# A change to a kernel

A Trainium2 kernel in raw Bass. Each change is traced through the code before it is run; then its result is given, and at the end why.

## The inputs

From the reference program:

~~~python
D_MODEL = 2048
BATCH = 1
SEQ = 256
DEPTH = 1
DEC_BATCH = 8
DEC_SEQ = 4
PAST_LEN = 2048
PAGE_SIZE = 128
HG_HEADS = 16
HG_DK = 128
HG_DV = 128
HG_CHUNK = 32
GDN_QK_HEADS = 16
GDN_V_HEADS = 32
GDN_DK = 128
GDN_DV = 128
GDN_CHUNK = 64
CONV_W = 4
D_FF = 4 * D_MODEL
NORM_EPS = 1e-6
HG_W = HG_HEADS * HG_DK
HG_VW = HG_HEADS * HG_DV
GDN_QK_W = GDN_QK_HEADS * GDN_DK
GDN_V_W = GDN_V_HEADS * GDN_DV
CONV_CH = 2 * GDN_QK_W + GDN_V_W
GDN_SCALE = GDN_DK ** -0.5
IN_SPLITS = (HG_W, HG_W, HG_VW, HG_VW, GDN_QK_W, GDN_QK_W, GDN_V_W, GDN_V_W, GDN_V_HEADS, GDN_V_HEADS, D_MODEL, D_MODEL)
N_IN = 4 * HG_W + 2 * GDN_QK_W + 2 * GDN_V_W + 2 * GDN_V_HEADS + 2 * D_MODEL
kernel_name = "hybrid_hgrn2_gdn_decoder_step"
_drawn_inputs = setup_inputs
def setup_inputs(seed: int = 0) -> dict:
    key = jax.random.key(seed)
    ks = jax.random.split(key, 24)
    f32 = jnp.float32
    def nrm(k, shape, scale):
        return jax.random.normal(k, shape, f32) * scale
    dt = jnp.exp(jax.random.uniform(ks[14], (DEPTH, GDN_V_HEADS), f32, math.log(1e-3), math.log(1e-1)))
    return {
        "x_prompt": nrm(ks[0], (BATCH, SEQ, D_MODEL), 1.0),
        "x_sample": nrm(ks[1], (DEC_BATCH, DEC_SEQ, D_MODEL), 1.0),
        "state_hgrn": nrm(ks[2], (DEPTH, DEC_BATCH, HG_HEADS, HG_DK, HG_DV), 0.5),
        "state_gdn": nrm(ks[3], (DEPTH, DEC_BATCH, GDN_V_HEADS, GDN_DK, GDN_DV), 0.1),
        "cache_conv": nrm(ks[4], (DEPTH, DEC_BATCH, CONV_W - 1, CONV_CH), 1.0),
        "c_prompt": nrm(ks[5], (BATCH, D_MODEL), 1.0),
        "c_sample": nrm(ks[6], (DEC_BATCH, D_MODEL), 1.0),
        "lb_logits": nrm(ks[7], (DEPTH + 1, HG_W), 0.1),
        "w_ada": nrm(ks[8], (DEPTH, D_MODEL, 6 * D_MODEL), 0.5 * D_MODEL ** -0.5),
        "b_ada": nrm(ks[9], (DEPTH, 6 * D_MODEL), 0.02),
        "norm_g": 1.0 + nrm(ks[10], (DEPTH, 4, D_MODEL), 0.02),
        "w_in": nrm(ks[11], (DEPTH, D_MODEL, N_IN), D_MODEL ** -0.5),
        "conv_w": nrm(ks[12], (DEPTH, CONV_W, CONV_CH), CONV_W ** -0.5),
        "A_log": jnp.log(jax.random.uniform(ks[13], (DEPTH, GDN_V_HEADS), f32, 1.0, 16.0)),
        "dt_bias": dt + jnp.log(-jnp.expm1(-dt)),
        "hg_norm_g": 1.0 + nrm(ks[15], (DEPTH, HG_DV), 0.02),
        "gdn_norm_g": 1.0 + nrm(ks[16], (DEPTH, GDN_DV), 0.02),
        "w_out_hg": nrm(ks[17], (DEPTH, HG_VW, D_MODEL), HG_VW ** -0.5),
        "w_out_gdn": nrm(ks[18], (DEPTH, GDN_V_W, D_MODEL), GDN_V_W ** -0.5),
        "w_o": nrm(ks[19], (DEPTH, D_MODEL, D_MODEL), D_MODEL ** -0.5),
        "w_up": nrm(ks[20], (DEPTH, D_MODEL, D_FF), D_MODEL ** -0.5),
        "w_down": nrm(ks[21], (DEPTH, D_FF, D_MODEL), D_FF ** -0.5),
    }
def setup_inputs(seed=0):
    import zlib
    import numpy as np
    out = dict(_drawn_inputs(seed))
    spreads = {}
    factors = {}
    for name, (base, spread) in spreads.items():
        noise = np.random.default_rng([zlib.crc32(name.encode()), seed]).standard_normal(out[name].shape)
        drawn = base * np.exp(spread * noise) if base else spread * noise
        out[name] = jnp.asarray(drawn.astype(out[name].dtype))
    for name, factor in factors.items():
        out[name] = (out[name] * factor).astype(out[name].dtype)
    return out
~~~

## The kernel

This version passes the check below. Parts that the changes do not touch are left out, as marked.

~~~python
from contextlib import ExitStack
import concourse.bass as bass
from concourse import mybir
F32 = mybir.dt.float32
F32R = mybir.dt.float32r
ALU = mybir.AluOpType
ACT = mybir.ActivationFunctionType
TABLE_SET = "natural_log_exp_and_others"
P = 128
RAW = 8
SPLIT = 4
PK = 4
# ... lines 13 to 57 left out
def hybrid_layer(nc, x_prompt, x_sample, state_hgrn, state_gdn, cache_conv, c_prompt, c_sample, lb_logits,
# ... lines 59 to 61 left out
    TP, D = x_prompt.shape[1:]
    NB, TS = x_sample.shape[:2]
    NS = NB * TS
    T = TP + NS
    KT = D // P
    HH = state_hgrn.shape[2]
    GH = state_gdn.shape[2]
    GJ = GH // 2
    HC, GC = 32, 64
# ... lines 71 to 112 left out
    with ExitStack() as ctx:
        def scoped(stack):
            def sb(name, shape, dt=F32):
                return stack.enter_context(nc.sbuf_tensor(name, shape, dt))
            return sb
        sb = scoped(ctx)
        sg = {n: ctx.enter_context(nc.semaphore(n)) for n in SIGNALS}
# ... lines 120 to 133 left out
        ident = sb("ident", [P, P])
        ones = sb("ones", [P, P])
        smask = sb("smask", [NS, NS])
        cm4 = sb("cm4", [NS, NB])
        cm64 = sb("cm64", [P, 2])
        m_incl = sb("m_incl", [P, P])
        m_str = sb("m_str", [P, P])
        m_str_s = sb("m_str_s", [NS, NS])
        levm = sb("levm", [P, LEV, P])
# ... lines 143 to 149 stand in the diff
            reset = sb("reset", [P, T])
            cm32 = sb("cm32", [P, P // HC])
            lbt = sb("lbt", [P, HH, 2])
            with ExitStack() as part:
                sb = scoped(part)
# ... lines 155 to 171 left out
            with ExitStack() as part:
# ... lines 173 to 180 left out
                htoks = sb("h_toks", [P, 2, P])
                hAT = sb("h_AT", [P, T])
# ... lines 183 to 188 left out
        UW = 3 + TP + NB * (3 + TS)
        CW = UW - 3
        with ExitStack() as part:
            sb = scoped(part)
            gU = sb("g_U", [P, 4, UW])
            gca = sb("g_ca", [P, UW])
# ... lines 195 to 207 stand in the diff
            gkT = sb("g_kT", [P, T])
            gqpT = sb("g_qpT", [P, 2, TP])
            gGR = sb("g_GR", [P, 2, 2, 2, P])
            gGRs = sb("g_GRs", [NS, 2, 2, NS])
            gA = sb("g_A", [P, 4, P])
            gAs = sb("g_As", [NS, 2, NS])
            glev = sb("g_lev", [P, 2, 4, P])
            glevs = sb("g_levs", [NS, 2, 2, NS])
# ... lines 216 to 241 stand in the diff
            sb = scoped(part)
# ... lines 243 to 255 left out
        acc = [ctx.enter_context(nc.psum_tensor(f"acc{i}", [P, 512], F32)) for i in range(2)]
        R = {b: ctx.enter_context(nc.psum_tensor(f"bank{b}", [P, 512], F32)) for b in range(2, 8)}
# ... lines 258 to 273 left out
        def _(sp):
# ... lines 275 to 293 left out
            def slab(at, k, weights, row, col):
                for h in range(2):
# ... lines 296 to 303 left out
                    sp.dma_start(raw[:, s:s + 2].rearrange("p a k c -> p (a k) c"),
                                 weights[:, bass.ds(k0, 8) if not isinstance(k0, int) else slice(k0, k0 + 8),
                                         bass.ds(col, P)]).then_inc(raw_in[s // 2], 16)
# ... lines 307 to 348 left out
            def store_y(n):
                for k in range(2):
                    sp.wait_ge(sg["y_out"], 2 * n + k + 1)
                    col = bass.ds(n * (2 * P) + k * P, P)
                    sp.dma_start(y_prompt[0].rearrange("(a p) d -> p a d", p=P)[:, :, col], ytok[:, k, 0:2, :]).then_inc(sg["y_stored"], 16)
                    sp.dma_start(y_sample.rearrange("b t d -> (b t) d")[:, col], ytok[0:NS, k, 2, :]).then_inc(sg["y_stored"], 16)
# ... lines 355 to 360 left out
            sp.wait_ge(sg["g_tail_stored"], 96 * GJ)
# ... lines 362 to 365 left out
        def _(pe):
            mm, turn = nc.tensor.matmul, nc.tensor.transpose
# ... lines 368 to 373 left out
            turn(R[3][:, P:2 * P], crow[:, 1, :], ident[:, :]).then_inc(sg["c_turned"], 1)
# ... lines 375 to 402 left out
            for j in range(KT):
# ... lines 404 to 407 left out
                turn(bank[:, TP:T], xs[:, j * P:(j + 1) * P], ident[0:NS, 0:NS]).then_inc(sg["x_turned"], 1)
# ... lines 409 to 428 left out
            for a in range(3):
                rows_ = P if a < 2 else NS
# ... lines 431 to 441 left out
            def hgrn_steps(s, n):
                if s == 0:
# ... lines 444 to 454 left out
                    mm(R[4][0:NS, TP:T], hX[:, 1, TP:T], hX[:, 0, TP:T], start=True, stop=True).then_inc(sg["h_turned"], 1)
# ... lines 456 to 465 left out
                if s == 15:
# ... lines 467 to 469 left out
                    pe.wait_ge(sg["h_t1"], n)
# ... lines 471 to 477 stand in the diff
                    for b in range(NB):
                        last = mm(R[7][:, TP + b * TS:TP + (b + 1) * TS], hS0[:, b, :], hX[:, 2, TP + b * TS:TP + (b + 1) * TS],
                                  start=False, stop=(b == NB - 1), skip_group_check=True)
# ... lines 481 to 501 left out
            def delta_first(s, j):
                if s == 4:
# ... lines 504 to 510 stand in the diff
                    pe.wait_ge(sg["g_tail"], j + 1)
# ... lines 512 to 522 left out
            def delta_second(s, n, halos):
                if s == 0:
                    pe.wait_ge(sg["g_tokqk"], EARLIER + n + 1)
                    pe.wait_ge(sg["g_ors"], n)
                    for bank, src in ((R[7], lambda a: gtq[:, a]), (R[4], lambda a: gtk[:, a]),
                                      (R[6], lambda a: gqp[:, a, 0]), (R[5], lambda a: gqp[:, a, 1])):
                        if bank is R[6]:
                            pe.wait_ge(sg["g_qp"], n + 1)
# ... lines 531 to 539 stand in the diff
                    for a in range(2):
                        if a == 1:
# ... lines 542 to 544 left out
                    mm(R[5][0:NS, 0:64], smask[:, :], gGRs[:, 0].rearrange("p e s -> p (e s)"), start=True, stop=True)
                    mm(R[5][0:NS, 64:128], m_str_s[:, :], gGRs[:, 1].rearrange("p e s -> p (e s)"), start=True,
                       stop=True).then_inc(sg["g_d"], 1)
                if s == 3:
# ... lines 549 to 556 left out
                    mm(R[5][0:NS, 160:192], gkT[:, TP:T], gqT[:, TP:T], start=True, stop=True).then_inc(sg["g_kk"], 1)
# ... lines 558 to 564 left out
                if s in PU:
# ... lines 566 to 570 left out
                        pe.wait_ge(sg["g_unew"], 5 * n + l - 1)
                    for p in range(4):
# ... lines 573 to 579 stand in the diff
                    pe.wait_ge(sg["g_pucp"], 5 * n + l)
                    if l == 1:
# ... lines 582 to 587 left out
                    if l < 5:
                        for p in range(4):
                            last = mm(R[6][:, p * P:(p + 1) * P], gPU[:, p, :], gT[:, p, :], start=True, stop=True)
# ... lines 591 to 594 left out
                if s == 12:
                    pe.wait_ge(sg["g_unew"], 5 * n + 1)
# ... lines 597 to 605 stand in the diff
                    pe.wait_ge(sg["g_s0"], 32 * (n + 1))
                    for e in range(2):
                        for b in range(NB):
# ... lines 609 to 611 left out
                if s == 16:
                    pe.wait_ge(sg["g_vt"], EARLIER + n + 1)
                    for e in range(2):
                        last = turn(R[5][0:NS, e * P:(e + 1) * P], guTs[:, e, :], ident[:, :])
                    last.then_inc(sg["g_vtt"], 1)
                if s in (20, 24):
                    e = (s - 20) // 4
                    pe.wait_ge(sg["g_vx"], 2 * n + e + 1)
                    pe.wait_ge(sg["g_qws"], n + 1)
# ... lines 621 to 627 stand in the diff
                    pe.wait_ge(sg["g_unew"], 5 * n + 5)
                    pe.wait_ge(sg["g_tnew"], 4 * n + 4)
                    for p in range(4):
                        mm(R[3][:, p * P:(p + 1) * P], gbek[:, p // 2, p % 2, :], gUi[:, p, :], start=True, stop=True)
                    for p in range(4):
                        bank = (R[2], R[6])[p // 2]
                        last = mm(bank[:, (p % 2) * P:(p % 2 + 1) * P], gUi[:, p, :], gbv[:, p // 2, p % 2, :], start=(p % 2 == 0),
                                  stop=False, skip_group_check=True)
                    last.then_inc(sg["g_w"], 1)
                if s in DS:
                    c = DS.index(s)
# ... lines 639 to 657 stand in the diff
                    pe.wait_ge(sg["g_attn"], n + 1)
                    pe.wait_ge(sg["g_st"], 4 * n + 3)
                    pe.wait_ge(sg["g_vt"], EARLIER + n + 1)
                    for e in range(2):
                        bank = (R[7], R[4])[e]
                        for a in range(2):
                            mm(bank[:, a * P:(a + 1) * P], gvn[:, a, e, :], gat[:, a, e, :], start=(a == 0), stop=False, skip_group_check=True)
# ... lines 665 to 708 left out
            for j in range(KT):
# ... lines 710 to 712 left out
                turn(R[3 + j % 2][:, TP:T], xin[0:NS, 2, j * P:(j + 1) * P], ident[0:NS, 0:NS]).then_inc(sg["w_xturned"], 1)
# ... lines 714 to 725 left out
            def result_turn(n):
                for k in range(2):
# ... lines 728 to 731 left out
                    turn(R[3 + k][0:NS, 2 * P:3 * P], tu[:, k, TP:T], ident[:, :]).then_inc(sg["y_turned"], 1)
            repeat(pe, result_turn, KT // 2)
        def sample_of(ap, width):
            return ap[..., TAIL:UW].rearrange("p (b s) -> p b s", s=3 + TS) if ap.ndim == 2 else \
                ap[:, :, TAIL:UW].rearrange("p c (b s) -> p c b s", s=3 + TS)
        @block.scalar
        def _(act):
# ... lines 739 to 747 left out
            for a in range(2):
                f(xjunk[:, :], xtok[:, a, :], ACT.Square, accum_out=xss[:, 0, a:a + 1]).then_inc(sg["pro_act"], 1)
                act.wait_ge(sg["pro_act"], a + 1)
            f(xjunk[0:NS, :], xs[:, :], ACT.Square, accum_out=xss[0:NS, 0, 2:3]).then_inc(sg["pro_act"], 1)
# ... lines 752 to 755 left out
            def ada(n):
                for k in range(2):
# ... lines 758 to 760 left out
                    f(modrow[:, k, :], acc[k][0:NC, :], ACT.Copy).then_inc(sg["ada_rows"], 1)
            repeat(act, ada, ADA_BLOCKS // 2)
            for j in range(KT):
                act.wait_ge(sg["a_tmp"], j + 1)
                f(ahi[:, j, :], atmp[:, j % 2, :], ACT.Copy).then_inc(sg["a_hi"], 1)
# ... lines 766 to 797 left out
            def hgrn_own(at, s, i):
# ... lines 799 to 822 left out
                if s == 24:
                    slab_done(at, 2)
                    act.wait_ge(sg["h_turned"], i)
                    f(hi_[:, :], acc[at.bank(2)][:, 0:T], ACT.Copy).then_inc(sg[f"acc_free{at.bank(2)}"], 1)
# ... lines 827 to 831 left out
            def hgrn_prev(s, n):
                if s == 1:
# ... lines 834 to 836 left out
                    f(htoks[0:NS, :, :], R[3][0:NS, 0:2 * P].rearrange("p (k d) -> p k d", d=P), ACT.Copy).then_inc(sg["h_tok"], 1)
                if s == 17:
                    act.wait_ge(sg["h_o"], n + 1)
                    act.wait_ge(sg["h_ss"], n)
                    f(hsq[:, :], R[7][:, 0:T], ACT.Square).then_inc(sg["h_sq"], 1)
# ... lines 842 to 847 left out
                if s == 23:
                    act.wait_ge(sg["h_out"], n + 1)
                    f(ohi[:, n, :] if isinstance(n, int) else ohi[:, bass.ds(n, 1), :].squeeze(1), hof[:, :], ACT.Copy).then_inc(sg["h_ohi"], 1)
# ... lines 851 to 884 left out
            def delta_own(at, s, j):
                if s in (8, 16, 24, 32):
# ... lines 887 to 889 left out
                    src = acc[at.bank(k)]
                    f(gU[:, k, 3:3 + TP], src[:, 0:TP], ACT.Copy)
                    f(sample_of(gU[:, k, :], TS)[:, :, 3:], src[:, TP:T].rearrange("p (b t) -> p b t", t=TS),
                      ACT.Copy).then_inc(sg[f"acc_free{at.bank(k)}"], 1)
# ... lines 894 to 901 left out
                if s == 43:
                    act.wait_ge(sg["g_turned"], j + 1)
# ... lines 904 to 910 stand in the diff
                    act.wait_ge(sg["g_ssln"], EARLIER + j + 1)
                    f(gss[:, 2], gss[:, 1], ACT.Exp, scale=-0.5).then_inc(sg["g_rs"], 1)
                    act.wait_ge(sg["g_tail_turned"], j + 1)
                    act.wait_ge(sg["g_tail_stored"], 96 * j)
                    f(gto[:, :, :], R[6][0:27, :].rearrange("p (k d) -> p k d", d=P), ACT.Copy).then_inc(sg["g_tail_out"], 1)
# ... lines 916 to 935 left out
            def delta_prev(s, n, slot):
                if s == 0:
                    act.wait_ge(sg["g_qk_turned"], n + 1)
                    f(gqT[:, :], R[7][:, 0:T], ACT.Copy)
                    f(gkT[:, :], R[4][:, 0:T], ACT.Copy).then_inc(sg["g_qkt"], 1)
# ... lines 941 to 945 left out
                if s == 2:
# ... lines 947 to 949 left out
                    f(gGRs[:, :].rearrange("p k e s -> p (k e s)"), R[5][0:NS, 0:128], ACT.Exp).then_inc(sg["g_ex"], 1)
# ... lines 951 to 959 left out
                if s == 12:
                    act.wait_ge(sg["g_uts"], EARLIER + n + 1)
                    f(gQW[:, :, :, 1, :], R[7][:, 0:2 * NS].rearrange("p (e b t) -> p e b t", e=2, t=TS), ACT.Copy,
                      scale=-1.0).then_inc(sg["g_qw"], 1)
                if s == 14:
                    act.wait_ge(sg["g_sw"], n + 1)
                    act.wait_ge(sg["g_oadd"], EARLIER + n)
# ... lines 967 to 973 stand in the diff
                if s in VN:
                    c = VN.index(s)
                    act.wait_ge(sg["g_ws"], 3 * n + c)
                    a, r0 = c // 2, GC * (c % 2)
                    f(gvn[r0:r0 + GC, a], (R[2], R[6])[a][r0:r0 + GC, 0:2 * P].rearrange("p (e v) -> p e v", v=P),
                      ACT.Copy).then_inc(sg["g_vn"], 1)
                if s == 42:
# ... lines 981 to 986 left out
                    f(gn1[:, :, :], go[:, :, :], ACT.Square).then_inc(sg["g_osq"], 1)
# ... lines 988 to 994 left out
                if s == 47:
                    act.wait_ge(sg["g_out"], EARLIER + n + 1)
                    f(ohi[:, bass.ds(2 * slot, 2), :] if not isinstance(slot, int) else ohi[:, 2 * slot:2 * slot + 2, :],
                      gn2[:, :, :], ACT.Copy).then_inc(sg["g_ohi"], 1)
# ... lines 999 to 1008 left out
            def first_half(at, n):
                for k in range(2):
# ... lines 1011 to 1013 left out
                    f(pb[:, k, :], acc[at.bank(k)][:, 0:T], ACT.Copy).then_inc(sg[f"acc_free{at.bank(k)}"], 1)
# ... lines 1015 to 1023 left out
            def both(at, n):
                for k in range(2):
                    slab_hi(at, k)
                    act.wait_ge(sg["t_s3"], 2 * n + k + 1)
                    f(mhi[:, bass.ds(2 * n + k, 1), :].squeeze(1), tt[:, k, :], ACT.Copy).then_inc(sg["m_hi"], 1)
# ... lines 1029 to 1031 left out
            def mixed(at, n):
                for k in range(2):
# ... lines 1034 to 1037 left out
                    f(tt[:, k, :], acc[at.bank(k)][:, 0:T], ACT.Square).then_inc(sg[f"acc_free{at.bank(k)}"], 1)
# ... lines 1039 to 1046 left out
            def residual_squares(n):
                for k in range(2):
                    act.wait_ge(sg["w_h"], 2 * n + k + 1)
                    act.wait_ge(sg["w_sum"], KT + 2 * n)
                    f(tt[:, k, :], block_of(res, n, k), ACT.Square).then_inc(sg["w_hsq"], 1)
            repeat(act, residual_squares, KT // 2)
            norm(2)
            with act.Fori(0, KT // 2) as n:
                for k in range(2):
                    act.wait_ge(sg["b_tmp"], EARLIER + 2 * n + k + 1)
                    f(block_of(ahi, n, k), tin[:, k, 1, :], ACT.Copy).then_inc(sg["b_hi"], 1)
            def up(g):
                with act.Fori(0, KT // 2) as n:
                    at = At(S_FF, n + g * KT, 2)
                    for k in range(2):
# ... lines 1062 to 1066 left out
                        f(block_of(ohi, n, k), tu[:, k, :], ACT.Copy).then_inc(sg["f_hi"], 1)
# ... lines 1068 to 1073 left out
            with act.Fori(0, KT // 2) as n:
                at = At(S_FF, n + FG * KT - KT // 2, 2)
                for k in range(2):
# ... lines 1077 to 1079 left out
                    f(tt[:, k, :], block_of(mix, n, k), ACT.Square).then_inc(sg["w_hsq"], 1)
            norm(3)
            def result_out(n):
                for k in range(2):
# ... lines 1084 to 1086 left out
                    f(ytok[0:NS, k, 2, :], R[3 + k][0:NS, TP:TP + P], ACT.Copy).then_inc(sg["y_out"], 1)
            repeat(act, result_out, KT // 2)
        @block.vector
        def _(dve):
            ts, tt_, stt, rec = nc.vector.tensor_scalar, nc.vector.tensor_tensor, nc.vector.scalar_tensor_tensor, nc.vector.reciprocal
            copy = nc.vector.tensor_copy
            MUL, ADD, SUB = ALU.mult, ALU.add, ALU.subtract
# ... lines 1094 to 1102 left out
            copy(vec[:, :, :], R[2][:, :].rearrange("p (q c) -> p q c", c=P)).then_inc(sg["vec_made"], 1)
# ... lines 1104 to 1107 left out
            tt_(lbx[:, 1, :], l1, lbx[:, 4, :], SUB).then_inc(sg["lb_diff"], 1)
# ... lines 1109 to 1122 left out
            ts(xs[:, :], xs[:, :], xss[0:NS, 2, 2:3], None, MUL).then_inc(sg["x_scaled"], 1)
            def ada(n):
                for k in range(2):
                    c = 2 * n + k
                    dve.wait_ge(sg["ada_turned"], c + 1)
                    tt_(mod[:, bass.ds(4 * c, 4), :], R[6 + k][:, 0:4 * NC].rearrange("p (q v) -> p q v", v=NC),
                        vec[:, 1, bass.ds(4 * c, 4)].unsqueeze(2).to_broadcast([P, 4, NC]), ADD).then_inc(sg["ada_free"], 1)
# ... lines 1130 to 1145 left out
            for j in range(KT):
# ... lines 1147 to 1151 left out
                tt_(alo[:, j, :], atmp[:, j % 2, :], ahi[:, j, :].bitcast(F32), SUB).then_inc(sg["a_lo"], 1)
            def split_lo(at, k):
# ... lines 1154 to 1157 left out
                tt_(wlo[:, s], raw[:, r], whi[:, s].bitcast(F32), SUB).then_inc(sg["lo_made"], 1)
# ... lines 1159 to 1171 left out
            ts(bg[hi2, 1, :], acc[0][hi2, 0:T], bgc[hi2, 0:1], None, ADD).then_inc(sg["acc_free0"], 1)
            dve.wait_ge(sg["acc_free0"], 1)
            dve.wait_ge(sg["soft_exp"], 2)
            ts(bg[hi2, 4, :], bg[hi2, 3, :], 1.0, None, ADD).then_inc(sg["soft_den"], 1)
# ... lines 1176 to 1178 left out
            ts(bg[hi2, 0, :], bg[hi2, 4, :], bgc[hi2, 2:3], -1.0, MUL, MUL).then_inc(sg["bg_made"], 1)
# ... lines 1180 to 1189 left out
            for a in range(3):
                m = P if a < 2 else NS
                sums = bgs[:, 0:128].rearrange("p (k a h) -> p k a h", k=2, a=2)[:, :, a] if a < 2 else \
                    bgs[0:NS, 128:192].rearrange("p (k h) -> p k h", k=2)
                copy(tab[0:m, :, a], bgT[0:m, a, 0:GH])
# ... lines 1195 to 1205 stand in the diff
                p_, s_ = ap[:, 0:TP].rearrange("p (c t) -> p c t", t=HC), ap[:, TP:T].rearrange("p (b t) -> p b t", t=TS)
                kp, ks = (HC // 2, TS // 2) if which == "middle" else (HC - 1, TS - 1)
                return (p_[:, :, kp:kp + 1].to_broadcast([P, NHC, HC]), s_[:, :, ks:ks + 1].to_broadcast([P, NB, TS]))
            def by_chunk(ap):
                return ap[:, 0:TP].rearrange("p (c t) -> p c t", t=HC), ap[:, TP:T].rearrange("p (b t) -> p b t", t=TS)
# ... lines 1211 to 1213 left out
            def hgrn_own(at, s, i):
                if s == 9:
                    dve.wait_ge(sg["h_decayed_p"], i)
                    silu(at, 0, i, "q", hq[:, :])
                    copy(hsc[:, :], lbt[:, i, :] if isinstance(i, int) else lbt[:, bass.ds(i, 1), :].squeeze(1)).then_inc(sg["h_sc"], 1)
                if s == 17:
# ... lines 1220 to 1222 left out
                    ts(hf[:, :], he[:, :], hsc[:, 1:2], hsc[:, 0:1], MUL, ADD).then_inc(sg["h_f"], 1)
                    dve.wait_ge(sg["h_f"], i + 1)
                    ts(hk[:, :], hf[:, :], -1.0, 1.0, MUL, ADD).then_inc(sg["h_k"], 1)
# ... lines 1226 to 1243 left out
            def hgrn_prev(at, s, n):
                if s == 1:
# ... lines 1246 to 1249 left out
                    tt_(hAT[0:NS, TP:T], R[4][0:NS, TP:T], smask[:, :], MUL).then_inc(sg["h_at"], 1)
                if s == 10:
# ... lines 1252 to 1254 left out
                    for c in range(NHC):
                        add = R[5 + c // 4][:, (c % 4) * P:(c % 4 + 1) * P]
                        if c == 0:
                            copy(hS[:, 0, :], add).then_inc(sg["h_step"], 1)
# ... lines 1259 to 1274 left out
                if s == 24:
# ... lines 1276 to 1278 left out
                    tt_(o_, hof[:, :], h_.bitcast(F32), SUB).then_inc(sg["h_olo"], 1)
# ... lines 1280 to 1307 left out
            dve.wait_ge(sg["h_stored"], 32 * HH)
# ... lines 1309 to 1315 stand in the diff
            def delta_own(at, s, j):
                if s == 5:
                    for k, (first, mul, size) in enumerate(((0, 1, 1), (GJ, 1, 1), (2 * GJ, 2, 2))):
                        src = taps[:, :, first + j * mul:first + j * mul + size] if isinstance(j, int) else \
                            taps[:, :, bass.ds(first + j * mul, size)]
# ... lines 1321 to 1327 stand in the diff
                    drained(at, k)
# ... lines 1329 to 1333 left out
                    ts(gca[:, 0:CW], gU[:, k, 0:CW], gcw[:, k, 0:1], None, MUL).then_inc(sg["g_part"], 1)
# ... lines 1335 to 1338 left out
                if s in (13, 21, 29, 37):
# ... lines 1340 to 1344 left out
                    tt_(gC[:, k, TP:T].rearrange("p (b t) -> p b t", t=TS), sample_of(gca[:, :], TS)[:, :, 0:TS],
                        sample_of(gce[:, :], TS)[:, :, 0:TS], MUL).then_inc(sg["g_c"], 1)
# ... lines 1347 to 1351 left out
                if s == 41:
                    dve.wait_ge(sg["g_sdec"], 2 * j)
                    dve.wait_ge(sg["g_st"], 4 * j)
                    dve.wait_ge(sg["g_tokd"], EARLIER + j)
                    copy(gsc[:, :, :], head(tab, 2 * j, 2)).then_inc(sg["g_sc"], 1)
                if s == 44:
                    dve.wait_ge(sg["g_rs"], EARLIER + j + 1)
                    dve.wait_ge(sg["g_sc"], EARLIER + j + 1)
# ... lines 1360 to 1370 left out
                if s in (42, 48):
# ... lines 1372 to 1376 left out
                    copy(gca[:, 0:T], acc[at.bank(4 + k)][:, 0:T]).then_inc(sg[f"acc_free{at.bank(4 + k)}"], 1)
# ... lines 1378 to 1384 left out
            def delta_prev(s, n, slot):
                if s == 4:
                    dve.wait_ge(sg["g_kk"], EARLIER + n + 1)
                    dve.wait_ge(sg["g_lev"], 6 * n)
                    dve.wait_ge(sg["g_attn"], n)
# ... lines 1390 to 1392 left out
                    for e in range(2):
                        last = stt(gAs[:, e, :], gGRs[:, 0, e, :], gsc[0:NS, e, 2:3], R[5][0:NS, 128:160], MUL, MUL)
# ... lines 1395 to 1397 left out
                    tt_(gQKms[:, :], R[5][0:NS, 160:192], smask[:, :], MUL).then_inc(sg["g_qkm"], 1)
                if s == 5:
                    silu_z(2 * n + 2, 1)
# ... lines 1401 to 1407 stand in the diff
                    dve.wait_ge(sg["g_ut"], 5 * n + l)
                    dve.wait_ge(sg["g_u1"], EARLIER + n + 1)
# ... lines 1410 to 1416 stand in the diff
                        tt_(gT[:, :, :], gT[:, :, :], R[6][:, :].rearrange("p (q s) -> p q s", s=P), SUB).then_inc(sg["g_tnew"], 1)
# ... lines 1418 to 1456 left out
                if s == 47:
                    dve.wait_ge(sg["g_ohi"], n + 1)
                    tt_(head(olo, 2 * slot, 2), gn2[:, :, :], head(ohi, 2 * slot, 2).bitcast(F32), SUB).then_inc(sg["g_olo"], 1)
# ... lines 1460 to 1479 left out
            def both(at, n):
                for k in range(2):
# ... lines 1482 to 1491 left out
                    tt_(block_of(mlo, n, k), tt[:, k, :], block_of(mhi, n, k).bitcast(F32), SUB).then_inc(sg["m_lo"], 1)
# ... lines 1493 to 1618 left out
        def _(pool):
            pt, ps = nc.gpsimd.tensor_tensor, nc.gpsimd.tensor_scalar
            MUL, SUB = ALU.mult, ALU.subtract
# ... lines 1622 to 1629 left out
            pool.dma_start(bgc[GH:2 * GH, 0:1], dt_bias.rearrange("o h -> h o")).then_inc(sg["small_in"], 16)
            pool.dma_start(bgc[GH:2 * GH, 1:2], A_log.rearrange("o h -> h o")).then_inc(sg["small_in"], 16)
# ... lines 1632 to 1668 left out
            def spread(n):
# ... lines 1670 to 1674 left out
                pt(hiXs[0:NS, :, :], htoks[0:NS, 1, :].unsqueeze(1).to_broadcast([NS, NB, P]),
                   cm4[:, :].unsqueeze(2).to_broadcast([NS, NB, P]), MUL).then_inc(sg["h_spread"], 1)
            def decayed(i):
# ... lines 1678 to 1681 left out
                pt(hX[:, 3, :], hk[:, :], hE[:, 3, :], MUL).then_inc(sg["h_decayed_p"], 1)
# ... lines 1683 to 1728 left out
            def conv_cols(t, j, c):
                first, mul, size = cols[c]
                v = t.rearrange("r (c p) -> r c p", p=P)
                return v[:, first + mul * j:first + mul * j + size, :] if isinstance(j, int) else \
                    v[:, bass.ds(first + mul * j, size), :]
# ... lines 1734 to 1740 stand in the diff
                for c in range(3):
                    pool.dma_start(conv_cols(conv_prompt[0, 0], j, c), gto[0:3, places[c], :]).then_inc(sg["g_tail_stored"], 16)
                    pool.dma_start(conv_cols(conv_sample[0].rearrange("b s c -> (b s) c"), j, c), gto[3:27, places[c], :]
                                   ).then_inc(sg["g_tail_stored"], 16)
# ... lines 1745 to 1750 left out
            def own(j):
                pool.wait_ge(sg["g_sc"], EARLIER + j + 1)
                pool.wait_ge(sg["g_attn"], j)
                pool.wait_ge(sg["g_a"], EARLIER + j)
                def g_of(rows_, a):
                    return gsc[0:rows_, :, 12 + a:13 + a].to_broadcast([rows_, 2, rows_])
                for a in range(2):
                    pt(gGR[:, a, 0], m_str[:, :].unsqueeze(1).to_broadcast([P, 2, P]), g_of(P, a), MUL)
                    pt(gGR[:, a, 1], m_incl[:, :].unsqueeze(1).to_broadcast([P, 2, P]), g_of(P, a), MUL)
                pt(gGRs[:, 0], m_str_s[:, :].unsqueeze(1).to_broadcast([NS, 2, NS]), g_of(NS, 2), MUL)
                last = pt(gGRs[:, 1], smask[:, :].unsqueeze(1).to_broadcast([NS, 2, NS]), g_of(NS, 2), MUL)
                last.then_inc(sg["g_gr"], 1)
# ... lines 1763 to 1774 stand in the diff
                    pool.wait_ge(sg["g_pu"], 5 * n)
                if l == 2:
# ... lines 1777 to 1784 left out
            def prev(n, between=None):
# ... lines 1786 to 1789 left out
                pt(gT[:, :, :], ident[:, :].unsqueeze(1).to_broadcast([P, 4, P]), glev[:, 0], SUB)
                pt(gTs[:, :, :], ident[0:NS, 0:NS].unsqueeze(1).to_broadcast([NS, 2, NS]), glevs[:, 0], SUB).then_inc(sg["g_t1"], 1)
                level(n, 2)
                pool.wait_ge(sg["g_qkm"], EARLIER + n + 1)
# ... lines 1794 to 1800 stand in the diff
                if not (isinstance(n, int) and n == 0):
                    store_prompt(n - 1)
                pool.wait_ge(sg["g_sw"], n + 1)
                for e in range(2):
# ... lines 1805 to 1813 stand in the diff
                pool.wait_ge(sg["g_snew"], 2 * n + 2)
                for e in range(2):
                    pool.dma_start(pair_of(gdn_sample, n)[e], gS0[:, e]).then_inc(sg["g_stored_s"], 16)
            def store_prompt(n):
                pool.wait_ge(sg["g_st"], 4 * (n + 1))
                out = gdn_prompt[0, 0].rearrange("(j e) d v -> j d e v", e=2)
                pool.dma_start(row(out, n), gS[:, NGC - 1]).then_inc(sg["g_stored"], 16)
# ... lines 1821 to 1887 left out
    for i, shape in enumerate(shapes):
# ... lines 1889 to 1892 left out
~~~

## The check

Each version is built for the chip and then run in the instruction-level simulator with its race detector on. The run must end, and the outputs must be finite and agree with the reference within bounds. A version can fail by a data race, a semaphore race, a deadlock, NaN or inf, wrong values, a read of memory that it has not written, or a refusal by the build. The simulator fills memory that was never written with NaN and refuses most reads of bytes that still belong to an earlier tile. The race detector takes semaphore waits and drains, with what follows from them, as order. Queue order serves between TensorE's matmuls and transposes, except in the row-tile case below; on another engine it does not order a compute instruction's write after an earlier compute instruction's read, whatever the distance. It also counts as data races, when nothing orders them, two engines on one PSUM bank and 32-partition quadrant, reads included; two matmuls from different row tiles of one tiling mode into one bank and quadrant; and two Pool instructions in which different Q7 cores both read or both write the same 16 partitions, the cores being counted from each operand's start partition. A wait on an engine's compute instruction covers its earlier compute instructions. Most reads of SBUF or PSUM bytes last written under another tensor's name are refused, padding included.

## Change 1, to the kernel above

~~~diff
--- before.py
+++ after.py
@@ -143,7 +143,7 @@
         eps = sb("eps", [P, 1])
         pa = sb("pa", [P, 2, T])
         pb = sb("pb", [P, 2, T])
-        tab = sb("tab", [P, GH, 27])
+        tab = sb("tab", [P, GH, 31])
         with ExitStack() as front:
             sb = scoped(front)
             hmask = sb("hmask", [P, P])
@@ -195,13 +195,14 @@
             gce = sb("g_ce", [P, UW])
             gC = sb("g_C", [P, 4, T])
             gz = sb("g_z", [P, 2, T])
-            gcc = sb("g_cc", [24, 4, P])
+            gcc = sb("g_cc", [P, 4, P])
             gtail = sb("g_tail", [P, 4, 27])
             gtq = sb("g_tq", [P, 3, P])
             gtk = sb("g_tk", [P, 3, P])
             gbv = sb("g_bv", [P, 3, 2, P])
             gbek = sb("g_bek", [P, 3, 2, P])
-            gkl = sb("g_kl", [P, 3, 2, P])
+            gkl = sb("g_kl", [P, 2, 2, 2, P])
+            gkls = sb("g_kls", [P, 2, P])
             gqp = sb("g_qp", [P, 3, 2, P])
             gvn = gqp
             gqT = sb("g_qT", [P, T])
@@ -216,26 +217,26 @@
             gQKm = sb("g_QKm", [P, 2, P])
             gQKms = sb("g_QKms", [NS, NS])
             gat = sb("g_at", [P, 2, 2, P])
-            gats = sb("g_ats", [NS, 2, NS])
+            gats = sb("g_ats", [P, 2, NS])
             gT = sb("g_T", [P, 4, P])
             gUi = sb("g_Ui", [P, 4, P])
             gTs = sb("g_Ts", [NS, 2, NS])
-            gUs = sb("g_Us", [NS, 2, NS])
+            gUs = sb("g_Us", [P, 2, NS])
             gPU = sb("g_PU", [P, 4, P])
             gPUs = sb("g_PUs", [NS, 2, NS])
             gQW = sb("g_QW", [P, 2, NB, 2, TS])
             gqws = sb("g_qws", [P, 2, NB, 2, TS])
             guTs = sb("g_uTs", [P, 2, NS])
-            gvns = sb("g_vns", [NS, 2, P])
+            gvns = sb("g_vns", [P, 2, P])
+            with ExitStack() as rows_out:
+                gto = scoped(rows_out)("g_to", [27, 4, P])
             gvX = sb("g_vX", [P, NB, P])
             gS = sb("g_S", [P, 4, 2, P])
             gS0 = sb("g_S0", [P, 2, NB, P])
             go = sb("g_o", [P, 2, T])
             gn1 = sb("g_n1", [P, 2, T])
             gn2 = sb("g_n2", [P, 2, T])
-            gjunk = sb("g_junk", [P, P])
-            gto = sb("g_to", [27, 4, P])
-            gsc = sb("g_sc", [P, 2, 27])
+            gsc = sb("g_sc", [P, 2, 31])
             gcw = sb("g_cw", [P, 4, 4])
             gss = sb("g_ss", [P, 3, 3, 2])
         with ExitStack() as part:
@@ -471,7 +472,7 @@
                     for a in range(2):
                         mm(R[7][:, a * P:(a + 1) * P], htok[:, 2 + a, :], hAT[:, a * P:(a + 1) * P], start=(a == 0), stop=False,
                            skip_group_check=True)
-                    mm(R[7][:, TP:T], htoks[0:NS, 1, :], hAT[0:NS, TP:T], start=False, stop=False, skip_group_check=True)
+                    mm(R[7][:, TP:T], htoks[:, 1, :], hAT[:, TP:T], start=False, stop=False, skip_group_check=True)
                     for c in range(1, NHC):
                         mm(R[7][:, c * HC:(c + 1) * HC], hS[:, c - 1, :], hX[:, 2, c * HC:(c + 1) * HC], start=False, stop=False,
                            skip_group_check=True)
@@ -504,7 +505,7 @@
                     pe.wait_ge(sg["g_cc"], 48 * (j + 1))
                     pe.wait_ge(sg["g_qkt"], EARLIER + j)
                     for k in range(4):
-                        last = mm(R[7][:, 24 * k:24 * k + 24], gcc[:, k, :], ident[0:24, 0:24], start=True, stop=True)
+                        last = turn(R[7][:, k * P:(k + 1) * P], gcc[:, k, :], ident[:, :])
                     last.then_inc(sg["g_halo_turned"], 1)
                 if s == 42:
                     pe.wait_ge(sg["g_c"], 4 * (j + 1))
@@ -531,9 +532,8 @@
                             pe.wait_ge(sg["g_tail_out"], n + 1)
                         if bank is R[5]:
                             pe.wait_ge(sg["g_tokv"], EARLIER + n + 1)
-                        for a in range(2):
-                            turn(bank[:, a * P:(a + 1) * P], src(a), ident[:, :])
-                        last = turn(bank[:, TP:T], src(2)[0:NS], ident[0:NS, 0:NS])
+                        for a in range(3):
+                            last = turn(bank[:, a * P:(a + 1) * P], src(a), ident[:, :])
                     last.then_inc(sg["g_qk_turned"], 1)
                 if s == 2:
                     pe.wait_ge(sg["g_gr"], EARLIER + n + 1)
@@ -573,7 +573,7 @@
                         last = mm(R[3][:, p * P:(p + 1) * P], glev[:, l % 2, p, :], gUi[:, p, :], start=True, stop=True)
                     if l == 1:
                         for e in range(2):
-                            last = mm(R[5][0:NS, e * NS:(e + 1) * NS], glevs[:, 1, e, :], gUs[:, e, :], start=True, stop=True)
+                            last = mm(R[5][0:NS, e * NS:(e + 1) * NS], glevs[:, 1, e, :], gUs[0:NS, e, :], start=True, stop=True)
                     last.then_inc(sg["g_pu"], 1)
                 if s in UT:
                     l = UT.index(s) + 1
@@ -597,9 +597,9 @@
                     pe.wait_ge(sg["g_tokd"], EARLIER + n + 1)
                     pe.wait_ge(sg["g_halo"], halos)
                     for e in range(2):
-                        mm(R[7][:, e * NS:(e + 1) * NS], gbek[0:NS, 2, e, :], gUs[:, e, :], start=True, stop=True)
+                        mm(R[7][:, e * NS:(e + 1) * NS], gbek[:, 2, e, :], gUs[:, e, :], start=True, stop=True)
                     for e in range(2):
-                        last = mm(R[7][:, 64 + e * NS:64 + (e + 1) * NS], gbv[0:NS, 2, e, :], gUs[:, e, :], start=True, stop=True)
+                        last = mm(R[7][:, 64 + e * NS:64 + (e + 1) * NS], gbv[:, 2, e, :], gUs[:, e, :], start=True, stop=True)
                     last.then_inc(sg["g_uts"], 1)
                 if s == 13:
                     pe.wait_ge(sg["g_qw"], n + 1)
@@ -621,7 +621,7 @@
                     pe.wait_ge(sg["g_vns"], n + 1)
                     pe.wait_ge(sg["g_snew"], 2 * n + e)
                     for a in range(2):
-                        last = mm(R[4 + a][:, :], gkl[:, 2, e, :], gvX[:, 4 * a:4 * a + 4, :].rearrange("p b v -> p (b v)"),
+                        last = mm(R[4 + a][:, :], gkls[:, e, :], gvX[:, 4 * a:4 * a + 4, :].rearrange("p b v -> p (b v)"),
                                   start=True, stop=True)
                     last.then_inc(sg["g_dss"], 1)
                 if s == 25:
@@ -639,19 +639,20 @@
                     pe.wait_ge(sg["g_vn"], 4 * n + c + 1)
                     pe.wait_ge(sg["g_snew"], 2 * n + 2)
                     pe.wait_ge(sg["g_st"], 4 * n + max(c - 1, 0))
-                    a, r0, col = c // 2, GC * (c % 2), 2 * P * (c % 2)
+                    a, col = c // 2, 2 * P * (c % 2)
                     for e in range(2):
-                        last = mm(R[5][:, col + e * P:col + (e + 1) * P], gkl[r0:r0 + GC, a, e, :], gvn[r0:r0 + GC, a, e, :],
+                        last = mm(R[5][:, col + e * P:col + (e + 1) * P], gkl[:, a, c % 2, e, :], gvn[:, a, e, :],
                                   start=True, stop=True, skip_group_check=True)
                     last.then_inc(sg["g_ds"], 1)
                 if s in WS:
                     c = WS.index(s) + 1
                     pe.wait_ge(sg["g_st"], 4 * n + c)
                     pe.wait_ge(sg["g_wcp"], EARLIER + n + 1)
-                    a, r0 = c // 2, GC * (c % 2)
+                    a = c // 2
+                    rows_ = slice(0, GC if c == 2 else P)
                     bank = (R[2], R[6])[a]
                     for e in range(2):
-                        last = mm(bank[r0:r0 + GC, e * P:(e + 1) * P], gPU[:, 2 * a + e, r0:r0 + GC], gS[:, c - 1, e, :],
+                        last = mm(bank[rows_, e * P:(e + 1) * P], gPU[:, 2 * a + e, rows_], gS[:, c - 1, e, :],
                                   start=False, stop=False, skip_group_check=True)
                     last.then_inc(sg["g_ws"], 1)
                 if s == 41:
@@ -904,7 +905,7 @@
                     for a in range(3):
                         m = P if a < 2 else NS
                         for k in range(2):
-                            last = f(gjunk[0:m, :], (R[2], R[3], R[5])[a][0:m, k * P:(k + 1) * P], ACT.Square,
+                            last = f(gqT[0:m, 0:P], (R[2], R[3], R[5])[a][0:m, k * P:(k + 1) * P], ACT.Square,
                                      accum_out=gss[0:m, 0, a, k:k + 1]).then_inc(sg["g_ss"], 1)
                             act.wait_ge(sg["g_ss"], EARLIER + 6 * j + 2 * a + k + 1)
                     f(gss[:, 1], gss[:, 0], ACT.Ln, bias=eps[:, :]).then_inc(sg["g_ssln"], 1)
@@ -967,7 +968,7 @@
                     f(gqws[:, :].rearrange("p e b k t -> p (e b k t)"), R[4][:, 0:128], ACT.Copy).then_inc(sg["g_qws"], 1)
                 if s == 17:
                     act.wait_ge(sg["g_vtt"], n + 1)
-                    f(gvns[:, :, :], R[5][0:NS, 0:2 * P].rearrange("p (e v) -> p e v", v=P), ACT.Copy).then_inc(sg["g_vns"], 1)
+                    f(gvns[0:NS, :, :], R[5][0:NS, 0:2 * P].rearrange("p (e v) -> p e v", v=P), ACT.Copy).then_inc(sg["g_vns"], 1)
                 if s == 26:
                     act.wait_ge(sg["g_w"], n + 1)
                     f(gPU[:, :, :], R[3][:, :].rearrange("p (q s) -> p q s", s=P), ACT.Copy, scale=-1.0).then_inc(sg["g_wcp"], 1)
@@ -1195,11 +1196,14 @@
                 copy(tab[0:m, :, 12 + a], bgT[0:m, a, GH:2 * GH])
                 for k in range(2):
                     copy(tab[0:m, :, 3 + 3 * k + a], sums[:, k])
+                for c in range(2 if a < 2 else 0):
+                    ts(tab[:, :, 27 + 2 * a + c], sums[:, 1], cm64[:, c:c + 1], None, MUL)
                 step(tt_(tab[0:m, :, 9 + a], bgT[0:m, a, 0:GH], sums[:, 0], MUL))
             copy(tab[:, :, 15:27], bgs[:, 192:576].rearrange("p (c h) -> p h c", h=GH)).then_inc(sg["tab_made"], 1)
             dve.wait_ge(sg["tab_made"], 1)
             for rows_ in (slice(NS, 2 * NS), slice(2 * NS, P)):
                 nc.vector.memset(hiXs[rows_, :, :], 0.0)
+                nc.vector.memset(hAT[rows_, TP:T], 0.0)
                 last = nc.vector.memset(htoks[rows_, :, :], 0.0)
             last.then_inc(sg["tab_made"], 1)
             def at_chunk(ap, which):
@@ -1309,7 +1313,16 @@
             nc.vector.memset(gU[:, :, 0:3], 0.0)
             for rows_ in (slice(NS, 2 * NS), slice(2 * NS, P)):
                 nc.vector.memset(gvX[rows_, :, :], 0.0)
-                nc.vector.memset(gkl[rows_, 2, :, :], 0.0)
+                nc.vector.memset(gkls[rows_, :, :], 0.0)
+                nc.vector.memset(gvns[rows_, :, :], 0.0)
+                nc.vector.memset(gats[rows_, :, :], 0.0)
+                nc.vector.memset(gUs[rows_, :, :], 0.0)
+                for t in (gtq, gtk):
+                    nc.vector.memset(t[rows_, 2, :], 0.0)
+                for t in (gqp, gbek, gbv):
+                    nc.vector.memset(t[rows_, 2, :, :], 0.0)
+            nc.vector.memset(gcc[:, :, :], 0.0)
+            nc.vector.memset(gkl[:, :, :, :, :], 0.0)
             nc.vector.memset(gss[:, :, :, :], 1.0).then_inc(sg["g_zero"], 1)
             def head(t, i, size=1):
                 return t[:, i:i + size] if isinstance(i, int) else t[:, bass.ds(i, size)]
@@ -1321,7 +1334,7 @@
                         last = copy(gcw[:, k:k + size, :].rearrange("p b a -> p a b"), src)
                     last.then_inc(sg["g_cw"], 1)
                     dve.wait_ge(sg["g_halo_turned"], j + 1)
-                    copy(sample_of(gU[:, :, :], 0)[:, :, :, 0:3], R[7][:, 0:96].rearrange("p (c b s) -> p c b s", c=4, b=NB)
+                    copy(sample_of(gU[:, :, :], 0)[:, :, :, 0:3], R[7][:, :].rearrange("p (c r) -> p c r", c=4)[:, :, 0:24].rearrange("p c (b s) -> p c b s", s=3)
                          ).then_inc(sg["g_halo"], 1)
                 if s in (10, 18, 26, 34):
                     k = (s - 10) // 8
@@ -1401,7 +1414,7 @@
                 if s == 7:
                     dve.wait_ge(sg["g_l1"], EARLIER + n + 1)
                     tt_(gUi[:, :, :], ident[:, :].unsqueeze(1).to_broadcast([P, 4, P]), R[2][:, :].rearrange("p (q s) -> p q s", s=P), SUB)
-                    tt_(gUs[:, :, :], ident[0:NS, 0:NS].unsqueeze(1).to_broadcast([NS, 2, NS]),
+                    tt_(gUs[0:NS, :, :], ident[0:NS, 0:NS].unsqueeze(1).to_broadcast([NS, 2, NS]),
                         R[4][0:NS, 0:2 * NS].rearrange("p (e s) -> p e s", s=NS), SUB).then_inc(sg["g_u1"], 1)
                 if s in UT:
                     l = UT.index(s) + 1
@@ -1410,7 +1423,7 @@
                     dve.wait_ge(sg["g_t1"], n + 1)
                     dve.wait_ge(sg["g_unew"], 5 * n + l - 1)
                     if l == 1:
-                        tt_(gUs[:, :, :], gUs[:, :, :], R[4][0:NS, 0:2 * NS].rearrange("p (e s) -> p e s", s=NS), SUB)
+                        tt_(gUs[0:NS, :, :], gUs[0:NS, :, :], R[4][0:NS, 0:2 * NS].rearrange("p (e s) -> p e s", s=NS), SUB)
                     tt_(gUi[:, :, :], gUi[:, :, :], R[2][:, :].rearrange("p (q s) -> p q s", s=P), SUB).then_inc(sg["g_unew"], 1)
                     if l < 5:
                         dve.wait_ge(sg["g_tnew"], 4 * n + l - 1)
@@ -1734,7 +1747,7 @@
             places = (slice(0, 1), slice(1, 2), slice(2, 4))
             def load_cache(j):
                 for c in range(3):
-                    pool.dma_start(gcc[:, places[c], :], conv_cols(cache_conv[0].rearrange("b s c -> (b s) c"), j, c)
+                    pool.dma_start(gcc[0:24, places[c], :], conv_cols(cache_conv[0].rearrange("b s c -> (b s) c"), j, c)
                                    ).then_inc(sg["g_cc"], 16)
             def store_tail(j):
                 pool.wait_ge(sg["g_tail_out"], j + 1)
@@ -1763,12 +1776,16 @@
                 pool.wait_ge(sg["g_tokqk"], EARLIER + j + 1)
                 pool.wait_ge(sg["g_o"], j)
                 pool.wait_ge(sg["g_ds"], 4 * j)
-                for out, src, col in ((gbek, gtk, 9), (gkl, gtk, 6)):
-                    for a in range(3):
-                        m = P if a < 2 else NS
-                        last = pt(out[0:m, a], src[0:m, a, :].unsqueeze(1).to_broadcast([m, 2, P]),
-                                  gsc[0:m, :, col + a:col + a + 1].to_broadcast([m, 2, P]), MUL)
-                last.then_inc(sg["g_tokd"], 1)
+                def scaled(out, m, a, col):
+                    return pt(out, gtk[0:m, a, :].unsqueeze(1).to_broadcast([m, 2, P]),
+                              gsc[0:m, :, col:col + 1].to_broadcast([m, 2, P]), MUL)
+                for a in range(3):
+                    m = P if a < 2 else NS
+                    scaled(gbek[0:m, a], m, a, 9 + a)
+                for a in range(2):
+                    for c in range(2):
+                        scaled(gkl[:, a, c], P, a, 27 + 2 * a + c)
+                scaled(gkls[0:NS], NS, 2, 8).then_inc(sg["g_tokd"], 1)
             def level(n, l):
                 if l == 0:
                     pool.wait_ge(sg["g_a"], EARLIER + n + 1)
@@ -1794,7 +1811,7 @@
                 pool.wait_ge(sg["g_o"], n)
                 for a in range(2):
                     pt(gat[:, a], gGR[:, a, 1], gQKm[:, a, :].unsqueeze(1).to_broadcast([P, 2, P]), MUL)
-                pt(gats[:, :, :], gGRs[:, 1], gQKms[:, :].unsqueeze(1).to_broadcast([NS, 2, NS]), MUL).then_inc(sg["g_attn"], 1)
+                pt(gats[0:NS, :, :], gGRs[:, 1], gQKms[:, :].unsqueeze(1).to_broadcast([NS, 2, NS]), MUL).then_inc(sg["g_attn"], 1)
                 level(n, 3)
                 level(n, 4)
                 store_tail(n)
@@ -1805,9 +1822,10 @@
                     pt(gS0[:, e], gS0[:, e], gsc[:, e, 19:27].unsqueeze(2).to_broadcast([P, NB, P]), MUL).then_inc(sg["g_sdec"], 1)
                 level(n, 5)
                 pool.wait_ge(sg["g_vns"], n + 1)
+                pool.wait_ge(sg["g_tail_stored"], 96 * (n + 1))
                 for e in range(2):
                     pool.wait_ge(sg["g_dss"], 2 * n + e)
-                    pt(gvX[0:NS, :, :], gvns[:, e, :].unsqueeze(1).to_broadcast([NS, NB, P]),
+                    pt(gvX[0:NS, :, :], gvns[0:NS, e, :].unsqueeze(1).to_broadcast([NS, NB, P]),
                        cm4[:, :].unsqueeze(2).to_broadcast([NS, NB, P]), MUL).then_inc(sg["g_vx"], 1)
                 if between:
                     between()
~~~

### Trace

1. The hunks, in order.
- `tab` grows from 27 to 31 columns per head.
- `gcc` takes 128 rows. `gkl` becomes [P,2,2,2,P], and `gkls` is new.
- `gats`, `gUs` and `gvns` take 128 rows. `gto` moves into a stack that closes just before `gvX` is allocated. `gjunk` goes, and `gsc` has 31 columns.
- The HGRN sample matmul contracts over 128 rows of `htoks` and `hAT`.
- The halo turn becomes four full transposes into R[7].
- The three tiles in `delta_second` s==0 are turned at full height.
- The `glevs` matmul reads `gUs[0:NS]`.
- s==12 uses K=128 for `gbek`, `gbv`, `gUs`.
- s in (20, 24) uses `gkls`.
- DS uses masked `gkl` at K=128. WS writes rows 0:128, or 0:64 for c==2.
- ACT: squares go into `gqT`, and the `gvns[0:NS]` write.
- DVE: four masked `tab` columns, a `hAT` memset, many memsets before `g_zero`, the halo copy, `gUs[0:NS]`.
- Pool: `gcc[0:24]` DMAs, the `scaled` helper, `gats[0:NS]`, a wait on `g_tail_stored`, `gvns[0:NS]`.

2. Space. In the GDN part `gkl` goes 3072 to 4096 bytes, `gkls` adds 1024, `tab` 512, `gsc` 32; `gjunk` returns 512 and `gto` 2048, since it lies under the 4096 bytes of `gvX`. The net is +32 bytes. The front part grows by 512. Totals cannot be formed because tensors are left out.

3. `gto` under `gvX`: are the uses ordered? `gto` occupies rows 0 to 26 and 2048 bytes; `gvX` rows 0 to 31 are rewritten by Pool.
- For n=0, ACT fills `gto` in own j=0, and `store_tail(0)` sends six DMAs, 6 x 16 = 96. Pool then waits `g_tail_stored` at 96 before writing `gvX`. The call `store_tail(n)` stands before that wait in `prev`, so the wait can be met. For n=15 the value is 1536 = 96*GJ, the same as SP's last wait.
- In the other direction, ACT's `gto` write for j=n+1 waits `g_tail_turned` at j+1. That turn sits in PE's s>=42 code, after the s==20 and 24 matmuls which read `gvX`. Those matmuls waited `g_vx` at 2n+2. One PE wait covers earlier PE work, so both Pool writes and PE reads precede the new `gto`.

4. Names on these bytes. PE reads all of `gvX`: rows 32 to 127 come from the DVE memset and `gto` never reaches them; rows 0 to 31 are wholly rewritten under `gvX` for each e. The DMAs read `gto[0:3]` and `gto[3:27]`, wholly written by `f(gto[:, :, :], ...)`. No read meets the other name.

5. Padding rows at K=128. `htoks` and `hAT[rows_, TP:T]` are zeroed on rows 32 to 127 ahead of PE's waits on later DVE work. `gtq`, `gtk`, `gqp`, `gbek`, `gbv` at index 2 are zeroed on the same rows, as are `gkls`, `gvns`, `gats`, `gUs`. The printed writers after that touch `[0:NS]` or `[0:m]` only. Under the name `gvn`, `gqp` is written by ACT at a = 0 and 1, never at index 2. PE follows through `g_tokqk`, taken here to be a DVE signal, which covers the memsets. Every row is written and zero, hence no NaN in the products.

6. `gcc` memset against DMA. `nc.vector.memset(gcc[:, :, :], 0.0)` covers rows 0 to 23, which `load_cache(0)` also writes. Is that DMA issued after `g_zero`? The lines where Pool first calls `load_cache` are left out. The buffer reuses bytes of the HGRN part, so Pool already needs some order there, but the printed lines do not decide which signal. This stays a risk.

7. Halo turn. Four [128,128] transposes fill R[7] columns 0 to 511, exactly 2 KiB. The copy takes columns k*128 + 0..23, split as b=8, s=3, giving [P,4,8,3] on both sides. PE waited `g_qkt` before reusing R[7], and s==12 waits `g_halo` before its own R[7] writes. The wider footprint meets no new holder.

8. s==0 turns. The index-2 tile lands in columns 256 to 383; readers take 0:T = 0:288. It fits in each bank, and the waits on `g_tail_out` and `g_tokv` stay in place.

9. DS with zeroed weights. For c=0, PE now also reads `gvn[64:128, 0]`, before VN c=1 fills it. Those rows still hold `gqp` values under the same tensor, finite, times zero in `gkl[:, 0, 0]`. Could ACT's VN c=1 write race with that read? VN c=1 waits `g_ws` 3n+1, raised by WS c=1, which comes after DS c=0 on PE (WS c=1 itself waits `g_st` 4n+1). c=2 against c=3 is the same with `g_ws` 3n+3. Ordered.

10. WS over 128 rows. For c=1, rows 0 to 63 of R[2] get an unwanted product, but VN c=0 has already copied them: WS waits `g_st` 4n+1, which needs DS c=0, which waits `g_vn` 4n+1. The same chain keeps ACT's read and PE's write of that bank apart. VN c=1 reads rows 64 to 127 only, with `gS[:, 0]` added. For c=2, rows 0:64 of R[6]; for c=3 all rows, rows 0:64 being spent. The values agree.

11. Mask columns. `sums[:, 1]` is what columns 6 and 7 hold; columns 27 to 30 take it times `cm64[:, c]`. `scaled(gkl[:, a, c], P, a, 27 + 2 * a + c)` matches, and `gkls` uses column 8 = 6+2. `cm64`'s maker is left out; name and shape fit a one-hot chunk mask. `copy(gsc, head(tab, ...))` has 31 columns on both sides.

12. `gqT` as scratch. ACT writes it at s==43 of own j, after `g_turned` j+1; PE's printed read at s==3 is earlier in its stream. Each square is followed by a wait on `g_ss`, and the next s==0 rewrites all of `gqT`. Readers in unprinted lines are not judged.

13. Pool reuse. `own(j)` waits `g_ds` 4j before rewriting `gkl` and `gkls`. `gkls` is last read at s==24; whether the last DS stands later is in the unprinted `DS` list, but the old sample rows of `gkl` relied on that very wait. All Pool operands start at partition 0, so the core split is equal.

14. Operand form. The full `gkl` memset has four contiguous free dimensions that fold into one; the Trainium skill does not say what the builder does with that. `gkls[rows_]` starts at 32 (32 rows) and 64 (64 rows).

15. Weighing. No printed line yields a fault. The riskiest new access is `gto` under `gvX`, closed by `pool.wait_ge(sg["g_tail_stored"], 96 * (n + 1))` one way and ACT's `g_tail_turned` wait the other. What remains open is the `gcc` memset against the first cache load, then space. The forecast is a pass.

Verdict before the run: it passes the check (chance of passing: 72 in 100).

### Result

The version passed the check. It also gave the right result on a Trainium2 chip.

## Why change 1 passed

A near version failed with a data race:

~~~text
RaceCondition: Serialization hazard (Pool instruction with Q7 core 4 reading SBUF partitions 64-79 then Pool instruction with Q7 core 0 reading SBUF partitions 64-79): the earlier instruction is Pool instruction #247 and engine Pool is only synchronized with Pool instructions through #184 when the current instruction issues; two Q7 cores both reading, or both writing, the same 16 SBUF partitions at the same time can corrupt data and hang the Pool engine (seen on trn2 hardware). Make the Pool engine wait for the earlier instruction's completion before it issues the current one.
Earlier instruction:
[cut]
~~~

From that version to this one:

~~~diff
--- before.py
+++ after.py
@@ -144,5 +144,5 @@
         pa = sb("pa", [P, 2, T])
         pb = sb("pb", [P, 2, T])
-        tab = sb("tab", [P, GH, 27])
+        tab = sb("tab", [P, GH, 31])
         with ExitStack() as front:
             sb = scoped(front)
@@ -237,5 +237,5 @@
             gn1 = sb("g_n1", [P, 2, T])
             gn2 = sb("g_n2", [P, 2, T])
-            gsc = sb("g_sc", [P, 2, 27])
+            gsc = sb("g_sc", [P, 2, 31])
             gcw = sb("g_cw", [P, 4, 4])
             gss = sb("g_ss", [P, 3, 3, 2])
@@ -1197,4 +1197,6 @@
                 for k in range(2):
                     copy(tab[0:m, :, 3 + 3 * k + a], sums[:, k])
+                for c in range(2 if a < 2 else 0):
+                    ts(tab[:, :, 27 + 2 * a + c], sums[:, 1], cm64[:, c:c + 1], None, MUL)
                 step(tt_(tab[0:m, :, 9 + a], bgT[0:m, a, 0:GH], sums[:, 0], MUL))
             copy(tab[:, :, 15:27], bgs[:, 192:576].rearrange("p (c h) -> p h c", h=GH)).then_inc(sg["tab_made"], 1)
@@ -1775,15 +1777,14 @@
                 pool.wait_ge(sg["g_o"], j)
                 pool.wait_ge(sg["g_ds"], 4 * j)
-                def scaled(out, rows_, a, col):
-                    shape = [rows_.stop - rows_.start, 2, P]
-                    return pt(out, gtk[rows_, a, :].unsqueeze(1).to_broadcast(shape),
-                              gsc[rows_, :, col + a:col + a + 1].to_broadcast(shape), MUL)
+                def scaled(out, m, a, col):
+                    return pt(out, gtk[0:m, a, :].unsqueeze(1).to_broadcast([m, 2, P]),
+                              gsc[0:m, :, col:col + 1].to_broadcast([m, 2, P]), MUL)
                 for a in range(3):
-                    scaled(gbek[0:P if a < 2 else NS, a], slice(0, P if a < 2 else NS), a, 9)
+                    m = P if a < 2 else NS
+                    scaled(gbek[0:m, a], m, a, 9 + a)
                 for a in range(2):
                     for c in range(2):
-                        rows_ = slice(c * GC, c * GC + GC)
-                        scaled(gkl[rows_, a, c], rows_, a, 6)
-                scaled(gkls[0:NS], slice(0, NS), 2, 6).then_inc(sg["g_tokd"], 1)
+                        scaled(gkl[:, a, c], P, a, 27 + 2 * a + c)
+                scaled(gkls[0:NS], NS, 2, 8).then_inc(sg["g_tokd"], 1)
             def level(n, l):
                 if l == 0:
~~~

The easiest place to break was the chunk split of `gkl` on Pool. A Pool compute instruction counts its Q7 cores from the start partition of each operand; that rule comes from the check's text and the message.

The near version sliced `rows_ = slice(c * GC, c * GC + GC)`, so for c=1 `gtk` and `gsc` were read from partition 64 and core 0 took partitions 64-79. Full-height products just before, such as those into `gbek`, have core 4 there. The message names core 4, then core 0, on 64-79, with Pool synchronised with itself only through #184 while the earlier instruction is #247. The pair is likely a full-height product followed by a c=1 half; the cut text does not name it.

The passing version runs `scaled(gkl[:, a, c], P, a, 27 + 2 * a + c)`: every operand starts at partition 0, so core 4 keeps 64-79 throughout. The other chunk's rows are zeroed by the scalar instead: `ts(tab[:, :, 27 + 2 * a + c], sums[:, 1], cm64[:, c:c + 1], None, MUL)`, with `tab` and `gsc` widened to 31 columns to carry it. DS can then contract over all 128 rows.

The trace in hindsight. Step 13 decided the case with "All Pool operands start at partition 0", and step 11 matched the masked columns, though neither tied the mask to keeping the cores aligned; step 15 ranked `gto` under `gvX` as the riskiest place instead.

Rested on left-out lines or a guess, among others: step 3 (where `g_tail_turned` is raised), step 5 (`g_tokqk` "taken here to be a DVE signal"), step 6 (the first `load_cache`), step 11 (the maker of `cm64`), step 12 (other `gqT` readers) and step 13 (the `DS` list). The pass settles space, the `gkl` memset's form and the `gcc` order for the check, and the right chip result is a separate observation.

To carry over. When a change splits a Pool operation by partition ranges, compare each operand's start partition with those of all earlier Pool instructions whose completion no wait or drain of Pool covers; a full-height operation with a zero mask in its scalar keeps each core on its own partitions.
